# A change to a kernel

A Trainium2 kernel in raw Bass. Each change is traced through the code before it is run; then its result is given, and at the end why.

## The inputs

From the reference program:

~~~python
D_MODEL = 1024
BATCH = 1
SEQ = 512
DEPTH = 2
GRID_W = 64
CTX_LEN = 256
HEAD_DIM = 64
N_MIXERS = 4
GROUP_HEADS = D_MODEL // (N_MIXERS * HEAD_DIM)
GROUP_WIDTH = GROUP_HEADS * HEAD_DIM
KV_HEADS = GROUP_HEADS // 2
KV_WIDTH = KV_HEADS * HEAD_DIM
Q_BLOCK = 128
WINDOW = 128
ROPE_THETA = 10000.0
GLA_DK = HEAD_DIM // 2
GLA_KW = GROUP_HEADS * GLA_DK
GLA_GATE_RANK = 16
GLA_GATE_TAU = 16.0
GLA_CHUNK = 64
MLSTM_CHUNK = 64
D_FF = 4 * D_MODEL
N_MOD = 6
EPS = 1e-6
NEG = -1e30
IN_SPLITS = (GROUP_WIDTH, KV_WIDTH, KV_WIDTH,
             GROUP_WIDTH, KV_WIDTH, KV_WIDTH,
             GLA_KW, GLA_KW, GROUP_WIDTH, GROUP_WIDTH, 2 * GLA_GATE_RANK,
             GROUP_WIDTH, GROUP_WIDTH, GROUP_WIDTH, GROUP_WIDTH,
             2 * GROUP_HEADS, 2 * GROUP_HEADS)
IN_WIDTH = sum(IN_SPLITS)
kernel_name = 'hybrid_parallel_heads_dit_block'
_drawn_inputs = setup_inputs
def setup_inputs(seed: int = 0) -> dict:
    key = jax.random.key(seed)
    ks = jax.random.split(key, 24)
    f32 = jnp.float32
    nrm = lambda k, shape, s: jax.random.normal(k, shape, f32) * s
    D = D_MODEL
    return {
        'x': nrm(ks[0], (BATCH, SEQ, D), 1.0),
        'c': nrm(ks[1], (BATCH, D), 1.0),
        'ctx': nrm(ks[2], (BATCH, CTX_LEN, D), 1.0),
        'c_ctx': nrm(ks[3], (D,), 1.0),
        'w_mod': nrm(ks[4], (DEPTH, D, N_MOD * D), 0.5 * D ** -0.5),
        'b_mod': nrm(ks[5], (DEPTH, N_MOD * D), 0.02),
        'g_norm1': 1.0 + nrm(ks[6], (DEPTH, D), 0.02),
        'g_norm2': 1.0 + nrm(ks[7], (DEPTH, D), 0.02),
        'w_in': nrm(ks[8], (DEPTH, D, IN_WIDTH), D ** -0.5),
        'g_q_a': 1.0 + nrm(ks[9], (DEPTH, HEAD_DIM), 0.02),
        'g_k_a': 1.0 + nrm(ks[10], (DEPTH, HEAD_DIM), 0.02),
        'g_q_b': 1.0 + nrm(ks[11], (DEPTH, HEAD_DIM), 0.02),
        'g_k_b': 1.0 + nrm(ks[12], (DEPTH, HEAD_DIM), 0.02),
        'sink_b': nrm(ks[13], (DEPTH, GROUP_HEADS), 0.5),
        'w_gla_gate': nrm(ks[14], (DEPTH, 2, GLA_GATE_RANK, GLA_KW), GLA_GATE_RANK ** -0.5),
        'b_gla_gate': nrm(ks[15], (DEPTH, 2, GLA_KW), 0.1),
        'g_gla_out': 1.0 + nrm(ks[16], (DEPTH, HEAD_DIM), 0.02),
        'b_mlstm_i': nrm(ks[17], (DEPTH, 2, GROUP_HEADS), 0.1),
        'b_mlstm_f': 3.0 + nrm(ks[18], (DEPTH, 2, GROUP_HEADS), 0.5),
        'g_mlstm_out': 1.0 + nrm(ks[19], (DEPTH, HEAD_DIM), 0.02),
        'w_out': nrm(ks[20], (DEPTH, D, D), D ** -0.5),
        'w_mlp1': nrm(ks[21], (DEPTH, D, D_FF), D ** -0.5),
        'w_mlp2': nrm(ks[22], (DEPTH, D_FF, D), D_FF ** -0.5),
    }
def setup_inputs(seed=0):
    import zlib
    import numpy as np
    out = dict(_drawn_inputs(seed))
    spreads = {}
    factors = {'g_norm1': 6.718,
     'g_norm2': 4.381,
     'g_q_a': 8.0,
     'g_k_a': 8.0,
     'g_q_b': 8.0,
     'g_k_b': 8.0,
     'sink_b': 8.0,
     'b_gla_gate': 8.0,
     'g_gla_out': 8.0,
     'b_mlstm_i': 64.0,
     'g_mlstm_out': 64.0}
    for name, (base, spread) in spreads.items():
        noise = np.random.default_rng([zlib.crc32(name.encode()), seed]).standard_normal(out[name].shape)
        drawn = base * np.exp(spread * noise) if base else spread * noise
        out[name] = __import__('jax').numpy.asarray(drawn.astype(out[name].dtype))
    for name, factor in factors.items():
        out[name] = (out[name] * factor).astype(out[name].dtype)
    return out
~~~

## The kernel

This version passes the check below. Parts that the changes do not touch are left out, as marked.

~~~python
import numpy as np
import concourse.bass as bass
from concourse import mybir
F32 = mybir.dt.float32
F32R = mybir.dt.float32r
BF16 = mybir.dt.bfloat16
U8 = mybir.dt.uint8
ALU = mybir.AluOpType
ACT = mybir.ActivationFunctionType
AX_X = mybir.AxisListType.X
P = 128
D_MODEL = 1024
# ... lines 13 to 15 left out
DEPTH = 2
GRID_W = 64
HD = 64
KD = D_MODEL // P
# ... lines 20 to 27 left out
N_MOD = 6
WC = 256
MOD_SLOTS = N_MOD * D_MODEL // WC
IN_SLOTS = 12
# ... lines 32 to 36 left out
FIRST_MODS = 8
FEATS = 13
# ... lines 39 to 45 left out
C_IDENT, C_BLOCK, C_SWAP = 0, P, 2 * P
C_COS = 3 * P
C_SIN = C_COS + SEQ
C_SEL = C_SIN + SEQ
C_HM = C_SEL + 8
C_KEEP = C_HM + 8
# ... lines 52 to 55 left out
V_C = 0
V_CC = KD
# ... lines 58 to 63 left out
class Tally:
    def __init__(self):
        self.n = 0
        self.term = None
    def add(self, k=1):
        self.n += k
        return self.at(0)
    def at(self, back):
        v = self.n + back
        return v if self.term is None else self.term + v
    def enter(self, i, per):
        self.start, self.per = self.n, per
        if i is not None:
            self.term = i * per
    def leave(self, times):
        assert self.n - self.start == self.per, (self.n, self.start, self.per)
        self.n = self.start + self.per * times
        self.term = None
def build(nc, x_in, ctx_in, w_big, w_mod, vecs, consts, gla_gate, rows, out):
# ... lines 83 to 86 left out
    def keep(name, shape, dt=F32):
        size = int(np.prod(shape)) * {F32: 4, F32R: 4, BF16: 2, U8: 1}[dt]
        off = cur[0]
        cur[0] += (size + 31) // 32 * 32
        return place(name, off, shape, dt)
    xT = keep("xT", [KD, T])
    raw = [keep(f"raw{r}", [KD, WC]) for r in range(2)]
    w_hi = [keep(f"w_hi{r}", [KD, WC], F32R) for r in range(2)]
    w_lo = [keep(f"w_lo{r}", [KD, WC], F32R) for r in range(2)]
    cst = keep("cst", [C_KEEP])
    ones = keep("ones", [1])
    lmask = keep("lmask", [8, P], U8)
    ident_b = keep("ident_b", [P], BF16)
    m_left = keep("m_left", [P], BF16)
    m_right = keep("m_right", [P], BF16)
    p_after = keep("p_after", [P], BF16)
# ... lines 103 to 112 stand in the diff
    eps = keep("eps", [1])
    mx = keep("mx", [2])
    tbl = keep("tbl", [2])
    nb = keep("nb", [2, 4])
    se = keep("se", [2, 4])
    es = keep("es", [2, 4])
    psum_e = keep("psum_e", [2, 4])
    rs = keep("rs", [2, 4])
    dex = keep("dex", [2, TILES])
    mp = keep("mp", [TILES])
    mend = keep("mend", [TILES])
    dec = keep("dec", [TILES])
    dcb = keep("dcb", [4, TILES])
    col = keep("col", [TILES, 2, 4, 4])
    ident = cst[:, C_IDENT:C_IDENT + P]
    block = cst[:, C_BLOCK:C_BLOCK + P]
    swap = cst[:, C_SWAP:C_SWAP + P]
# ... lines 130 to 136 stand in the diff
    RU = RS + KD * TB
    RV = RU + 16 * TB
    END = RV + 6 * 260 * 4 + 6 * 256 * 4 + 6 * 512 * 4
# ... lines 140 to 143 left out
    SLOT = KD * WC * 4
    xin = [place(f"xin{j}", RU + j * D_MODEL * 4, [D_MODEL]) for j in range(TILES)]
    first_at = [RS + j * SLOT for j in range(3)] + [RU + (3 + j) * SLOT for j in range(3)] + [RH, RH + SLOT]
    first_mod = [place(f"first_mod{j}", a, [KD, WC]) for j, a in enumerate(first_at)]
    mod_rows = place("mod_rows", RV + 5 * T * 4, [FIRST_MODS * WC])
# ... lines 149 to 153 left out
    ft = [None] * FEATS
# ... lines 155 to 157 left out
    for i in range(6, FEATS):
# ... lines 159 to 206 left out
    ps = nc.alloc_psum_tensor("ps", [P, 4096], F32)
    def bank(b, a=0, n=512):
        return ps[:, b * 512 + a:b * 512 + a + n]
    def pair(g, a=0, n=1024):
        return bank(2 * (g % 2), a, n)
    S = {}
    def sem(name):
        if name not in S:
            S[name] = nc.alloc_semaphore(name)
        return S[name]
# ... lines 217 to 219 left out
        return ap.unsqueeze(2).to_broadcast([ap.shape[0], ap.shape[1], n])
    def mod_after(l, s):
# ... lines 222 to 227 stand in the diff
        b = (V_L if l == 0 else 0) + i
        return vcol[l][:, b:b + n]
    def att_units(l):
# ... lines 231 to 253 left out
    def n_q(l):
        return T if l < DEPTH - 1 else SEQ
    def token_tiles(l, s, m):
        if l == DEPTH - 1 and s in (GATE_SLOT, GATE_SLOT + 1):
# ... lines 258 to 264 left out
    with blk:
        @blk.sync
        def _(sp):
            sp.dma_start(vin[0:V_ALL, :], vecs[0:V_ALL, :]).then_inc(sem("c_landed"), 16)
            sp.dma_start(vin1[0:LV, :], vecs[V_ALL:V_ALL + LV, :]).then_inc(sem("c_landed"), 16)
            sp.dma_start(cst[:], consts[:, 0:C_KEEP]).then_inc(sem("c_landed"), 16)
            for j in range(TILES):
                src = x_in[cols(j), :] if j < LAT_TILES else ctx_in[cols(j - LAT_TILES), :]
                sp.dma_start(xin[j][:], src).then_inc(sem(f"x_landed{j}"), 16)
            mods = Tally()
            wts = Tally()
            def load_mod(idx):
# ... lines 277 to 286 stand in the diff
                wts.add()
            def wslot(n):
# ... lines 289 to 291 left out
            for j in range(FIRST_MODS):
                sp.dma_start(first_mod[j][:], mslot(j)).then_inc(sem(f"first_mod_landed{j}"), 16)
            sp.dma_start(cload[:], consts[:, C_KEEP:C_ALL]).then_inc(sem("masks_landed"), 16)
            load_w(wslot(0), 0)
            load_mod(mslot(FIRST_MODS))
            load_w(wslot(1), 1)
            for l in range(DEPTH):
                sp.dma_start(rowc[:], rows[l:l + 1, :].to_broadcast([P, rows.shape[1]])).then_inc(sem("lay_landed"), 16)
                sp.dma_start(wg[:], gla_gate[l]).then_inc(sem("lay_landed"), 16)
                w0 = l * LAYER_SLOTS
                for s in range(IN_SLOTS + OUT_SLOTS):
                    if mod_after(l, s) is not None and s > 0:
                        load_mod(mslot(mod_after(l, s)))
                    load_w(wslot(w0 + s + 2), w0 + s + 2)
                q0 = w0 + IN_SLOTS + OUT_SLOTS
                n_loop = QUARTERS if l < DEPTH - 1 else QUARTERS - 1
# ... lines 308 to 314 stand in the diff
                                     .rearrange("o p (k m) -> p (o k) m", k=KD))
                        load_w(w_big[bass.ds(i * 8 + (q0 + s + 2), 1)].rearrange("o p (k m) -> p (o k) m", k=KD),
                               q0 + s + 2)
                wts.leave(n_loop)
                mods.leave(n_loop)
                if l == DEPTH - 1:
                    for s in range(QW1 + QW2 - 2):
                        load_w(wslot(q0 + 8 * n_loop + s + 2), q0 + 8 * n_loop + s + 2)
                if l == 0:
                    sp.wait_ge(sem("x_done"), 8 * (1 + QUARTERS))
            for j in range(LAT_TILES):
                sp.wait_ge(sem("out_ready"), j + 1)
                sp.dma_start(out[cols(j), :], xout[j % 2][:]).then_inc(sem(f"out_stored{j % 2}"), 16)
            for r in range(2):
                sp.wait_ge(sem(f"out_stored{r}"), 16 * (LAT_TILES // 2))
        @blk.gpsimd
        def _(gp):
            def low(n, r, raw_r):
                gp.wait_ge(sem("hi_ready"), n)
                nc.gpsimd.tensor_tensor(w_lo[r][:], raw[raw_r][:], w_hi[r][:].bitcast(F32),
# ... lines 335 to 340 left out
            def T_(name):
                return c.setdefault(name, Tally())
# ... lines 343 to 388 left out
        def _(act):
# ... lines 390 to 392 left out
            def T_(name):
                return c.setdefault(name, Tally())
# ... lines 395 to 398 left out
            def split_hi(w, i=None, per=0):
# ... lines 400 to 409 left out
                nc.scalar.activation(w_hi[w % 2][:], raw[raw_of(w)][:], ACT.Copy).then_inc(sem("hi_ready"), 1)
# ... lines 411 to 415 left out
            own = Tally()
            def step(ins):
                ins.then_inc(sem("act_step"), 1)
                act.wait_ge(sem("act_step"), own.add())
# ... lines 420 to 633 left out
            def mlp_quarter(l, n_t, w0, i, last, norm_next=None):
# ... lines 635 to 638 left out
                for s in range(QW1 + QW2):
                    for m in range(2):
                        g = 2 * s + m
                        big.add()
                        if s < QW1:
                            act.wait_ge(sem("big_done"), big.at(0))
                            if g >= 2:
                                act.wait_ge(sem("sq2_ready"), T_("sq2").at(0))
# ... lines 647 to 654 left out
                    if not (last and s >= QW1 + QW2 - 2) and not (norm_next is not None and s == QW1 + QW2 - 1):
                        split_hi(w0 + s + 2, i)
                    if norm_next is not None and s >= QW1:
                        square(2 * (s - QW1) + 1, n_t, norm_next)
            x_total = 0
            for l in range(DEPTH):
# ... lines 661 to 677 left out
                for s in range(OUT_SLOTS):
                    big.add(2)
                    square(2 * s, n_t, x_total)
                    if s < OUT_SLOTS - 1:
                        split_hi(w0 + IN_SLOTS + s + 2)
                    square(2 * s + 1, n_t, x_total)
                norm(l, 2, n_t, x_total, split=w0 + IN_SLOTS + OUT_SLOTS + 1)
                n_loop = QUARTERS - 1
                q0 = w0 + IN_SLOTS + OUT_SLOTS
                with act.Fori(0, n_loop) as i:
                    big.enter(i, 16)
                    T_("sq2").enter(i, 8)
# ... lines 690 to 693 left out
                mlp_quarter(l, n_t, q0 + 8 * n_loop, None, l == DEPTH - 1, x_total if l < DEPTH - 1 else None)
        @blk.vector
        def _(dve):
            c = {}
            def T_(name):
                return c.setdefault(name, Tally())
            big = Tally()
            own = Tally()
            def step(ins):
                ins.then_inc(sem("dve_step"), 1)
                dve.wait_ge(sem("dve_step"), own.add())
            stage_n = [0]
            def stage_end():
                dve.drain().then_inc(sem("stage_done"), 1)
                stage_n[0] += 3
# ... lines 709 to 714 stand in the diff
            v.tensor_copy(vcol[0][:], bank(7, 0, V_ALL)).then_inc(sem("v_cols"), 1)
            dve.wait_ge(sem("v_cols"), 1)
# ... lines 717 to 724 stand in the diff
                v.tensor_copy(lmask[:], cload[:, 0:8 * P].rearrange("p (a b) -> p a b", a=8))
                v.tensor_copy(ident_b[:], ident)
# ... lines 727 to 731 left out
            mod_n = Tally()
            sum_n = Tally()
            def mod_out(l, s, i=None):
                dve.wait_ge(sem("mod_used"), mod_n.at(FIRST_MODS + 1))
                mod_n.add()
                if i is None:
                    a, b = modt[l][:, 4 * s:4 * s + 4], lvec(l, LV_BMOD + 2 * s, 2)
                else:
                    a = modt[l][:, bass.ds(i * (4 * Q_MODS) + 4 * s, 4)]
# ... lines 741 to 766 stand in the diff
                    if k >= 2:
                        dve.wait_ge(sem("acc_added"), T_("acc").n + k - 1)
# ... lines 769 to 773 left out
            def norm(l, which, n_t):
                mt = modt[l][:].rearrange("p (m c) -> p m c", c=2)
                m0 = 8 if which == 1 else 32
# ... lines 777 to 784 stand in the diff
                                    bc(lvec(0, LV_BMOD, 2 * FIRST_MODS), 2), ALU.add).then_inc(sem("mod_out"), 1)
                dve.wait_ge(sem("mod_out"), mod_n.at(1))
# ... lines 787 to 804 left out
            def in_proj(l):
                for s in range(IN_SLOTS):
# ... lines 807 to 814 stand in the diff
                            gate(l, 0)
                        if m == 0 and s == GATE_SLOT + 2:
                            gate(l, 1)
                        if g == FEATS:
                            continue
                        big.add()
                        if g < FEATS:
                            continue
                        dve.wait_ge(sem("big_done"), big.at(0))
# ... lines 824 to 827 left out
                        elif s == GATE_SLOT + 3:
                            dst = vc[:, j0:j0 + n, :]
                        elif s == GATE_SLOT + 4:
# ... lines 831 to 835 left out
                    if has_mod:
                        mod_out(0, mod_after(l, s))
                v.memset(vd1[:, :, :, 64:65], 1.0)
            def mlstm_gates(l, part):
# ... lines 840 to 843 left out
                if part == 0:
                    dve.wait_ge(sem("ft_ready"), FEATS * (l + 1))
# ... lines 846 to 852 left out
                elif part == 1:
# ... lines 854 to 856 left out
                    one = ones[64:68, 0:1].to_broadcast([4, P])
                    one1 = ones[96:100, 0:1].to_broadcast([4, P])
# ... lines 859 to 863 left out
                elif part in (2, 3):
# ... lines 865 to 898 left out
            def gate(l, which):
                nj = n_q(l) // P
                half = ro[:, 0:nj, which * 256:(which + 1) * 256]
# ... lines 902 to 907 left out
                v.tensor_tensor(half, half, gain, ALU.mult).then_inc(sem("gate_ready"), 1)
# ... lines 909 to 948 left out
            def log_decays(n):
# ... lines 950 to 954 left out
                if n in (3, 5):
                    d = (n - 3) // 2
                    dve.wait_ge(sem("softplus_ready"), T_("sp").add())
# ... lines 958 to 1006 left out
            def gla(l):
# ... lines 1008 to 1043 left out
                def merge(it):
# ... lines 1045 to 1047 left out
                    if it >= 1:
                        dve.wait_ge(sem("lev_merged"), T_("mm").n)
                    for t in range(nt):
                        k = T_("mm").n
                        dve.wait_ge(sem("lev_done"), T_("lev").n + T_("mm").add() - T_("mm0").n)
                        v.copy_predicated(sacc[:, t], lmask[:, li, :].unsqueeze(1).to_broadcast([P, 4, P]),
                                          bank(k % 4).rearrange("p (h t) -> p h t", h=4)).then_inc(sem("lev_merged"), 1)
# ... lines 1055 to 1067 left out
            def mlstm(l):
# ... lines 1069 to 1074 left out
                for s in range(TILES):
# ... lines 1076 to 1102 left out
                    for d in outs:
# ... lines 1104 to 1106 left out
                        intra = bank(4 + d, 0, 260).rearrange("p (h c) -> p h c", h=4)
# ... lines 1108 to 1145 left out
            def residual(l, n_t, k, ga):
                mt = modt[l][:].rearrange("p (m c) -> p m c", c=2)
                dve.wait_ge(sem("big_done"), big.add())
                v_ = T_("xd")
                for c_i, a, b in [(0, 0, SEQ)] + ([(1, SEQ, T)] if n_t == T else []):
                    ins = v.scalar_tensor_tensor(xT[:, k, a:b], pair(k, a, b - a), mt[:, ga + k, c_i:c_i + 1],
# ... lines 1152 to 1154 left out
            def mlp_quarter(l, n_t, i, norm_next=False):
# ... lines 1156 to 1158 left out
                                    hid_hi[:, m, 0:n_t].bitcast(F32), ALU.subtract).then_inc(sem("hid_ready"), 1)
                dve.wait_ge(sem("x_done"), T_("xd").at(0))
                for s in range(QW1 + QW2):
# ... lines 1162 to 1172 stand in the diff
                            if g >= 2:
                                dve.wait_ge(sem("hid_ready"), T_("hh2").at(0))
# ... lines 1175 to 1184 left out
                    if has_mod:
                        mod_out(1, s if i is not None else s + Q_MODS * (QUARTERS - 1), i)
            for l in range(DEPTH):
# ... lines 1188 to 1200 left out
                stage_end()
                finish(l)
# ... lines 1203 to 1210 stand in the diff
                        add_square(2 * s + m, n_t)
                    if has_mod:
                        mod_out(0, mod_after(l, IN_SLOTS + s))
# ... lines 1214 to 1221 stand in the diff
                    mlp_quarter(l, n_t, i)
                for t, per in looped:
                    t.leave(n_loop)
                mlp_quarter(l, n_t, None, norm_next=l < DEPTH - 1)
# ... lines 1226 to 1231 left out
        def _(pe):
            c = {}
            def T_(name):
                return c.setdefault(name, Tally())
            mm = nc.tensor.matmul
# ... lines 1237 to 1242 left out
            nc.tensor.transpose(bank(7, P, LV), vin1[0:LV, :], ident[0:LV, 0:LV])
            nc.tensor.transpose(bank(7, 0, V_ALL), vin[0:V_ALL, :], ident[0:V_ALL, 0:V_ALL]).then_inc(sem("v_trans"), 1)
            for j in range(TILES):
                pe.wait_ge(sem(f"x_landed{j}"), 16)
                if j >= 2:
                    pe.wait_ge(sem("x_in"), j - 1)
# ... lines 1249 to 1274 stand in the diff
                return ((w_hi[r], 0), (w_hi[r], 1), (w_lo[r], 0))
            def feature_pair(g, r, mov, n_t, ready):
                spans = [(0, SEQ)] + ([(SEQ, T)] if n_t == T else [])
                for k in range(KD):
                    pe.wait_ge(ready[0], ready[1] + k + 1)
                    for m in range(2):
                        for q, (w, hl) in enumerate(passes(r)):
                            for a, b in spans:
                                ins = mm(pair(g + m, a, b - a), w[:, k, m * P:(m + 1) * P], mov[hl][:, k, a:b],
# ... lines 1284 to 1286 left out
            def feature_group(g, r, m, mov, n_t, ready=None):
                spans = [(0, SEQ)] + ([(SEQ, T)] if n_t == T else [])
                for k in range(KD):
                    if ready is not None:
                        pe.wait_ge(ready[0], ready[1] + k + 1)
                    for q, (w, hl) in enumerate(passes(r)):
                        for a, b in spans:
                            ins = mm(pair(g, a, b - a), w[:, k, m * P:(m + 1) * P], mov[hl][:, k, a:b],
                                     start=(k == 0 and q == 0), stop=(k == KD - 1 and q == 2))
                ins.then_inc(sem("big_done"), 1)
            def norm_sum(n_t):
                pe.wait_ge(sem("acc_added"), T_("acc").add(KD - 1))
                all_ones = ones[:, 0:1].to_broadcast([P, P])
                ins = mm(bank(4), all_ones, tmp[2][:, 0:SEQ], start=True, stop=True)
                if n_t == T:
                    ins = mm(bank(5, 0, CTX), all_ones, tmp[2][:, SEQ:T], start=True, stop=True)
                ins.then_inc(sem("ms_ready"), 1)
            def gate_columns(q):
# ... lines 1305 to 1308 left out
                for j in range(TILES):
                    ins = nc.tensor.transpose(bank(4, j * P, P), (r1, r2)[q][:, cols(j)], ident)
                ins.then_inc(sem("r_trans"), 1)
                if q == 1:
                    for d in range(2):
                        for p_ in range(2):
                            for hf in range(2):
                                h = 4 * d + 2 * p_ + hf
                                a = 7 * 512 + (2 * d + p_) * TILES
                                ins = mm(ps[64 * hf:64 * hf + 64, a:a + TILES], sel[:, h:h + 1].to_broadcast([P, 64]),
                                         dec[:], start=True, stop=True)
                    ins.then_inc(sem("dec_done"), 1)
            def in_proj(l):
# ... lines 1322 to 1330 stand in the diff
                            pe.wait_ge(sem("ft_ready"), ft0 + min(g - 1, FEATS))
                        elif g > FEATS + 1:
                            n = g - FEATS - 2
# ... lines 1334 to 1337 left out
                        elif g == 1:
                            continue
                        elif g < FEATS:
# ... lines 1341 to 1346 stand in the diff
                                for k in range(KD):
                                    for q, (w, hl) in enumerate(passes(r)):
                                        ins = mm(pair(g, (j - j0) * 256, 256), (h_hi, h_lo)[hl][:, k, cols(j)],
# ... lines 1350 to 1357 stand in the diff
                    pe.wait_ge(sem("sqab_ready"), T_("sqab").add())
                    if i >= 2:
                        pe.wait_ge(sem("lnab_done"), T_("lnab").n + i - 1)
                    ins = mm(pair(i, 0, SEQ), block, rab[:, i, 0:SEQ], start=True, stop=True)
                    if n_q(l) == T or i not in Q_FEATS:
                        ins = mm(pair(i, SEQ, CTX), block, rab[:, i, SEQ:T], start=True, stop=True)
                    ins.then_inc(sem("msab_ready"), 1)
                def turn(i):
                    pe.wait_ge(sem("gswap_ready"), T_("gsw").add())
                    mm(bank(4 + i % 4), gswap[:], ft[i][:, 0:SEQ], start=True, stop=True).then_inc(sem("rot_done"), 1)
# ... lines 1368 to 1371 left out
                for d in range(2):
                    pe.wait_ge(sem("lnab_done"), T_("lnab").n + 5 + d)
                    pe.wait_ge(sem("lay_landed"), 32 * (l + 1))
                    mm(pair(d, 0, SEQ), wg[:, d, :], ft[12][:, 0:SEQ], start=True, stop=True)
                    mm(pair(d, SEQ, CTX), wg[:, d, :], ft[12][:, SEQ:T], start=True, stop=True)\
                        .then_inc(sem("pre_done"), 1)
                T_("lnab").add(6)
            def attention(l):
# ... lines 1380 to 1384 left out
                def scores(u):
# ... lines 1386 to 1393 left out
                    if lo < 512:
                        mm(pair(u, lo, 512 - lo), q, k_[:, keys[0] * P:keys[0] * P + 512 - lo], start=True,
                           stop=not masks)
                        for x_, (mk, at) in enumerate(masks):
                            mm(pair(u, at, P), ident_b[:], mk[:], start=False, stop=(x_ == len(masks) - 1))
                    mm(pair(u, 512, CTX), q, k_[:, SEQ:T], start=True, stop=True).then_inc(sem("sc_done"), 1)
                def transposes(u):
# ... lines 1401 to 1405 left out
                    for t in range(len(keys)):
                        ins = nc.tensor.transpose(bank(4, t * P, P), prob[u % 2][:, cols(t)], ident)
# ... lines 1408 to 1429 left out
            def gla(l):
# ... lines 1431 to 1445 left out
                for hf, (j0, nt) in enumerate(halves(l)):
                    for li in range(8):
# ... lines 1448 to 1451 left out
                        for t in range(nt):
# ... lines 1453 to 1456 left out
                            mm(bank(k % 4), kk, qbd[b][:, t], start=True, stop=True).then_inc(sem("lev_done"), 1)
                            T_("mm").add()
                    pe.wait_ge(sem("lev_merged"), T_("mg").n + T_("mm").n - T_("mm0").n)
# ... lines 1460 to 1477 left out
            def mlstm(l):
# ... lines 1479 to 1488 left out
                for s in range(TILES):
# ... lines 1490 to 1493 left out
                    for d in outs:
                        j = ORDER[d][s]
                        mk = (p_after, p_before)[d]
                        mm(bank(d), ident_b[:], mk[:].unsqueeze(1).to_broadcast([P, 4, P]), start=True, stop=False)
                        for h in range(4):
                            ins = mm(bank(d, h * P, P), sel[:, 4 * d + h:4 * d + h + 1].to_broadcast([P, P]),
# ... lines 1500 to 1503 left out
                        for p_ in range(2):
                            ins = mm(bank(2 + d, p_ * 256, 256), ft[10 + p_][:, cols(j)],
                                     qdb[:, 2 * p_:2 * p_ + 2, cols(j)], start=True, stop=True)
                        ins.then_inc(sem("qk_done"), 1)
                    if s < TILES - 1:
                        for d in range(2):
# ... lines 1510 to 1513 left out
                            for h in range(4):
                                hf = h % 2
                                a = d * 512 + (h // 2) * 65
                                ins = mm(ps[64 * hf:64 * hf + 64, a:a + 65], ktd[:, j, h * 64:h * 64 + 64],
# ... lines 1518 to 1521 left out
                    for d in outs:
# ... lines 1523 to 1528 left out
                        for h in range(4):
                            mm(bank(6 + d, h * 65, 65), qdb[:, h, cols(j)], cst_d[:, d, cur_, h // 2, :],
                               start=True, stop=True)
                        for h in range(4):
                            ins = mm(bank(4 + d, h * 65, 65), wb[s % 2][:, d, h, :], vd1[:, j, h, :],
# ... lines 1534 to 1536 left out
            def finish(l):
                nj = TILES if l == 0 else LAT_TILES
                lo0 = T_("ytl").n
                for j in range(nj):
# ... lines 1541 to 1543 left out
                    for k in range(KD):
                        ins = nc.tensor.transpose(pair(j, k * P, P), y[:, j, k * P:(k + 1) * P], ident)
                    ins.then_inc(sem("yt_done"), 1)
                T_("ytl").add(nj)
                pe.wait_ge(sem("yt_ready"), T_("ytl").n)
            def out_proj(l, n_t):
# ... lines 1550 to 1569 stand in the diff
                        elif g < 10:
                            pe.wait_ge(sem("relu_done"), T_("relu").at(g - 9 if s >= QW1 else -1))
                        else:
                            pe.wait_ge(sem("x_done"), T_("xd").at(-1))
                        if s < QW1:
                            if g == 0:
                                feature_pair(0, r, (h_hi, h_lo), n_t, (sem("h_ready"), T_("h").n - KD))
                            elif g >= 2:
                                feature_group(g, r, m, (h_hi, h_lo), n_t)
                            T_("relu").add()
                        else:
                            if g == 2 * QW1:
                                feature_group(g, r, m, (hid_hi, hid_lo), n_t, (sem("hid_ready"), T_("hid").at(0)))
                                T_("hid").add(8)
# ... lines 1584 to 1591 stand in the diff
                    pe.wait_ge(sem("cs_ready"), 1)
                    pe.wait_ge(sem("x_in"), TILES)
                    first_mods(0, 4)
                norm_sum(T)
                if l == 0:
                    first_mods(4, FIRST_MODS)
# ... lines 1598 to 1606 left out
                stage_end()
                finish(l)
                out_proj(l, n_t)
# ... lines 1610 to 1617 stand in the diff
                    mlp_quarter(l, n_t)
                for t, per in looped:
                    t.leave(n_loop)
                if l == DEPTH - 1:
                    mlp_quarter(l, n_t)
            pe.wait_ge(sem("x_done"), T_("xd").n)
            for j in range(LAT_TILES):
                if j >= 2:
                    pe.wait_ge(sem("out_ready"), j - 1)
                for k in range(KD):
                    ins = nc.tensor.transpose(pair(j, k * P, P), xT[:, k, cols(j)], ident)
                ins.then_inc(sem("out_trans"), 1)
def _slots(w, widths=WC):
    k, m = w.shape
    return w.reshape(k // P, P, m // widths, widths).transpose(2, 1, 0, 3).reshape(m // widths, P, -1)
def _in_columns():
# ... lines 1634 to 1636 left out
    at, c = {}, 0
    for n, w in names:
        at[n] = np.arange(c, c + w)
        c += w
    def q_pair(n, p):
        return np.concatenate([at[n][64 * p:64 * p + 64], at[n][64 * (p + 2):64 * (p + 2) + 64]])
    gates = -np.ones(P, dtype=np.int64)
    gates[0:4] = at["id"][0:4]
    gates[32:36] = at["id"][4:8]
    gates[16:32] = at["gc"][0:16]
    gates[48:64] = at["gc"][16:32]
    gates[64:68] = at["fd"][0:4]
    gates[96:100] = at["fd"][4:8]
    return np.concatenate([q_pair("qa", 0), q_pair("qa", 1), at["ka"], q_pair("qb", 0), q_pair("qb", 1), at["kb"],
                           at["qc"], at["kc"], at["qd"], at["kd"], gates, -np.ones(P, dtype=np.int64),
                           at["rc"], at["od"], at["va"], at["vb"], at["vc"], at["vd"]])
def _constants():
# ... lines 1654 to 1669 left out
    c[:, C_COS:C_COS + SEQ] = np.cos(ang).T[idx]
    c[:, C_SIN:C_SIN + SEQ] = np.sin(ang).T[idx]
# ... lines 1672 to 1678 stand in the diff
        same = (s_ // (2 * h)) == (t_ // (2 * h))
        c[:, C_LEVEL + (i + 1) * P:C_LEVEL + (i + 2) * P] = same & ((s_ // h) != (t_ // h))
# ... lines 1681 to 1683 left out
def kernel(**inputs):
# ... lines 1685 to 1688 left out
    slots, mods, vrows, gate, row_list = [], [], [a["c"][0].reshape(KD, P), a["c_ctx"].reshape(KD, P)], [], []
    for l in range(DEPTH):
        mods.append(_slots(a["w_mod"][l]))
# ... lines 1692 to 1710 left out
    arrays = {
        "x_in": a["x"][0], "ctx_in": a["ctx"][0], "w_big": np.concatenate(slots), "w_modl": np.concatenate(mods),
# ... lines 1713 to 1720 left out
~~~

## The check

Each version is built for the chip and then run in the instruction-level simulator with its race detector on. The run must end, and the outputs must be finite and agree with the reference within bounds. A version can fail by a data race, a semaphore race, a deadlock, NaN or inf, wrong values, a read of memory that it has not written, or a refusal by the build. The simulator fills memory that was never written with NaN and refuses most reads of bytes that still belong to an earlier tile.

## Change 1, to the kernel above

~~~diff
--- before.py
+++ after.py
@@ -103,10 +103,11 @@
     p_before = keep("p_before", [P], BF16)
     vcol = [keep("vcol0", [V_ALL]), keep("vcol1", [LV])]
     cs = keep("cs", [KD, 2])
+    csw = keep("csw", [KD, 32])
     modt = [keep(f"modt{l}", [2 * 48]) for l in range(DEPTH)]
     gs = keep("gs", [KD, 2])
     mod_acc_at = cur[0]
-    mod_acc = keep("mod_acc", [2, WC])
+    mod_acc = keep("mod_acc", [WC])
     wg = keep("wg", [2, P])
     rowc = keep("rowc", [4 + 2 * 256])
     nsink = keep("nsink", [4])
@@ -130,7 +131,8 @@
     cos = cst[:, C_COS:C_COS + SEQ]
     sin = cst[:, C_SIN:C_SIN + SEQ]
     sel = cst[:, C_SEL:C_SEL + 8]
-    hm8 = cst[:, C_HM:C_HM + 8]
+    hm8 = cst[:, C_HM:C_HM + 4]
+    row2 = cst[:, C_HM + 4:C_HM + 6]
     TB = T * 4
     RH = cur[0]
     RS = RH + KD * TB
@@ -222,6 +224,8 @@
         if l == 0 and s < IN_SLOTS + OUT_SLOTS:
             return FIRST_MODS + s
         return None
+    def mod_half(s):
+        return 0 if s in (0, FEATS // 2, IN_SLOTS - 1) else 1
     Q_MODS = MOD_SLOTS // QUARTERS
     N_W = DEPTH * LAYER_SLOTS
     def lvec(l, i, n=1):
@@ -277,10 +281,10 @@
                 if mods.term is not None or mods.n > 0:
                     sp.wait_ge(sem("mod_summed"), mods.at(0))
                 sp.dma_start(raw[1][:], idx).then_inc(sem("mod_landed"), 16)
-                mods.add(2)
+                mods.add()
             def load_w(idx, w):
                 if w == ONE_RAW:
-                    sp.wait_ge(sem("mod_summed"), 2 * (DEPTH * MOD_SLOTS - FIRST_MODS))
+                    sp.wait_ge(sem("mod_summed"), DEPTH * MOD_SLOTS - FIRST_MODS)
                 elif w > 0:
                     sp.wait_ge(sem("lo_ready"), wts.at(0 if w < ONE_RAW else -1))
                 sp.dma_start(raw[raw_of(w)][:], idx).then_inc(landed(w)[0], 16)
@@ -308,7 +312,7 @@
                 mods_per = Q_MODS if l == 0 else 0
                 with sp.Fori(0, n_loop) as i:
                     wts.enter(i, 8)
-                    mods.enter(i, 2 * mods_per)
+                    mods.enter(i, mods_per)
                     for s in range(QW1 + QW2):
                         if s < mods_per:
                             load_mod(w_mod[bass.ds(i * Q_MODS + (MOD_SLOTS + s), 1)]
@@ -709,6 +713,7 @@
                 dve.wait_ge(sem("stage_done"), stage_n[0])
             v = nc.vector
             v.memset(ones[:], 1.0)
+            v.memset(csw[:], 0.0).then_inc(sem("csw_zero"), 1)
             v.memset(eps[:], EPS).then_inc(sem("ones_ready"), 1)
             dve.wait_ge(sem("v_trans"), 1)
             v.tensor_copy(vcol[1][:], bank(7, P, LV))
@@ -717,8 +722,9 @@
             dve.wait_ge(sem("c_exp"), 1)
             step(v.tensor_scalar(cs[:], cs[:], 1.0, None, ALU.add))
             step(v.reciprocal(cs[:], cs[:]))
-            v.tensor_tensor(cs[:, :, 0], cs[:, :, 0], vcol[0][:, V_C:V_C + KD], ALU.mult)
-            v.tensor_tensor(cs[:, :, 1], cs[:, :, 1], vcol[0][:, V_CC:V_CC + KD], ALU.mult).then_inc(sem("cs_ready"), 1)
+            dve.wait_ge(sem("csw_zero"), 1)
+            v.tensor_tensor(csw[:, :, 0], cs[:, :, 0], vcol[0][:, V_C:V_C + KD], ALU.mult)
+            v.tensor_tensor(csw[:, :, 1], cs[:, :, 1], vcol[0][:, V_CC:V_CC + KD], ALU.mult).then_inc(sem("cs_ready"), 1)
             def make_masks():
                 dve.wait_ge(sem("masks_landed"), 16)
                 dve.wait_ge(sem("c_landed"), 48)
@@ -741,26 +747,11 @@
                     b = vcol[l][:, bass.ds(i * (2 * Q_MODS) + (LV_BMOD + 2 * s), 2)]
                 v.tensor_tensor(a.rearrange("p (m c) -> p m c", c=2), bank(6, 0, 4).rearrange("p (m c) -> p m c", c=2),
                                 bc(b, 2), ALU.add).then_inc(sem("mod_out"), 1)
-            def mod_sum(half):
-                if half == 0:
-                    dve.wait_ge(sem("mod_landed"), sum_n.at(1) * 16)
-                    dve.wait_ge(sem("mod_used"), sum_n.at(FIRST_MODS))
-                for k in range(4 * half, 4 * half + 4):
-                    for c_i in range(2):
-                        if k == 0:
-                            ins = v.tensor_scalar(mod_acc[:, c_i, :], raw[1][:, k, :], cs[:, k, c_i:c_i + 1], None,
-                                                  ALU.mult)
-                        else:
-                            dve.wait_ge(sem("dve_step"), own.at(0 if (k, c_i) == (KD - 1, 1) else -1))
-                            ins = v.scalar_tensor_tensor(mod_acc[:, c_i, :], raw[1][:, k, :], cs[:, k, c_i:c_i + 1],
-                                                         mod_acc[:, c_i, :], ALU.mult, ALU.add)
-                        if k < KD - 1:
-                            ins.then_inc(sem("dve_step"), 1)
-                            own.add()
-                        else:
-                            ins.then_inc(sem("mod_summed"), 1)
-                if half == 1:
-                    sum_n.add()
+            def mod_copy():
+                dve.wait_ge(sem("mod_summed"), sum_n.at(1))
+                dve.wait_ge(sem("mod_used"), sum_n.at(FIRST_MODS))
+                v.tensor_copy(mod_acc[:], bank(7, 256, WC)).then_inc(sem("mod_copied"), 1)
+                sum_n.add()
             def add_square(k, n_t):
                 if k > 0:
                     dve.wait_ge(sem("sq_ready"), T_("sq").n + k + 1)
@@ -777,8 +768,8 @@
                 if l == 0 and which == 1:
                     for r in range(2):
                         dve.wait_ge(sem("mod_used"), FIRST_MODS // 2 * (r + 1))
-                        v.tensor_copy(mod_rows[0:2, r * 1024:(r + 1) * 1024],
-                                      ps[0:2, r * 1024:(r + 1) * 1024]).then_inc(sem("mod_rows_ready"), 1)
+                        v.tensor_copy(mod_rows[:, r * 1024:(r + 1) * 1024],
+                                      ps[:, r * 1024:(r + 1) * 1024]).then_inc(sem("mod_rows_ready"), 1)
                     dve.wait_ge(sem("mod_cols"), 1)
                     v.tensor_tensor(modt[0][:, 0:4 * FIRST_MODS].rearrange("p (m c) -> p m c", c=2),
                                     bank(6, 0, 4 * FIRST_MODS).rearrange("p (m c) -> p m c", c=2),
@@ -807,8 +798,8 @@
                     has_mod = mod_after(l, s) is not None
                     for m in range(2):
                         g = 2 * s + m
-                        if has_mod:
-                            mod_sum(m)
+                        if has_mod and m == mod_half(s):
+                            mod_copy()
                         if m == 0 and s >= GATE_SLOT:
                             mlstm_gates(l, s - GATE_SLOT)
                         if m == 0 and s == GATE_SLOT + 1:
@@ -1162,11 +1153,8 @@
                     has_mod = l == 0 and s < Q_MODS
                     for m in range(2):
                         g = 2 * s + m
-                        if has_mod and s > 0:
-                            mod_sum(m)
-                        elif has_mod and m == 0:
-                            mod_sum(0)
-                            mod_sum(1)
+                        if has_mod and m == (1 if s > 0 else 0):
+                            mod_copy()
                         if s < QW1:
                             big.add()
                             dve.wait_ge(sem("relu_done"), T_("relu").add())
@@ -1203,8 +1191,8 @@
                 for s in range(OUT_SLOTS):
                     has_mod = mod_after(l, IN_SLOTS + s) is not None
                     for m in range(2):
-                        if has_mod:
-                            mod_sum(m)
+                        if has_mod and m == 1:
+                            mod_copy()
                         if s == 0 and m == 0:
                             dve.wait_ge(sem("mod_out"), mod_n.at(1))
                         residual(l, n_t, 2 * s + m, 16)
@@ -1214,8 +1202,7 @@
                 norm(l, 2, n_t)
                 n_loop = QUARTERS - 1
                 looped = [(big, 16), (T_("relu"), 8), (T_("hh2"), 8), (T_("xd"), 8),
-                          (mod_n, Q_MODS if l == 0 else 0), (sum_n, Q_MODS if l == 0 else 0),
-                          (own, Q_MODS * 2 * (KD - 1) if l == 0 else 0)]
+                          (mod_n, Q_MODS if l == 0 else 0), (sum_n, Q_MODS if l == 0 else 0)]
                 with dve.Fori(0, n_loop) as i:
                     for t, per in looped:
                         t.enter(i, per)
@@ -1249,26 +1236,30 @@
                 for k in range(KD):
                     ins = nc.tensor.transpose(pair(j, k * P, P), xin[j][:, k * P:(k + 1) * P], ident)
                 ins.then_inc(sem("x_trans"), 1)
-            mods, wts = Tally(), Tally()
+            mods, mods_in, wts = Tally(), Tally(), Tally()
+            def mod_rows_of(at, w):
+                for k in range(KD):
+                    g = k % 4
+                    ins = mm(ps[32 * g:32 * g + 32, at:at + WC], csw[:, k, :], w[:, k, :],
+                             start=(k < 4), stop=(k >= KD - 4))
+                return ins
             def first_mods(a, b):
                 for j in range(a, b):
                     pe.wait_ge(sem(f"first_mod_landed{j}"), 16)
-                    for k in range(KD):
-                        ins = mm(ps[0:2, j * WC:(j + 1) * WC], cs[:, k, :], first_mod[j][:, k, :],
-                                 start=(k == 0), stop=(k == KD - 1))
-                    ins.then_inc(sem("mod_used"), 1)
+                    mod_rows_of(j * WC, first_mod[j]).then_inc(sem("mod_used"), 1)
             def first_mods_columns():
                 pe.wait_ge(sem("mod_rows_ready"), 2)
                 for m in range(2 * FIRST_MODS):
-                    ins = nc.tensor.transpose(bank(6, 2 * m, 2), mod_rows[0:2, m * P:(m + 1) * P], ident[0:2, 0:2])
+                    ins = mm(bank(6, 2 * m, 2), mod_rows[:, m * P:(m + 1) * P], row2, start=True, stop=True)
                 ins.then_inc(sem("mod_cols"), 1)
-            def mod_slot():
-                pe.wait_ge(sem("mod_summed"), mods.add(2))
+            def mod_rows_sum():
+                pe.wait_ge(sem("mod_landed"), mods_in.add() * 16)
+                mod_rows_of(7 * 512 + 256, raw[1]).then_inc(sem("mod_summed"), 1)
+            def mod_columns():
+                pe.wait_ge(sem("mod_copied"), mods.add())
                 pe.wait_ge(sem("mod_out"), mods_out.add())
                 for m in range(2):
-                    for c_i in range(2):
-                        ins = mm(bank(6, 2 * m + c_i, 1), mod_acc[:, c_i, m * P:(m + 1) * P], ones[:, 0:1],
-                                 start=True, stop=True)
+                    ins = mm(bank(6, 2 * m, 2), mod_acc[:, m * P:(m + 1) * P], row2, start=True, stop=True)
                 ins.then_inc(sem("mod_used"), 1)
             mods_out = Tally()
             def passes(r):
@@ -1322,9 +1313,14 @@
                 ft0, vt0, h0 = T_("ft").n, T_("vt").n, T_("h").n
                 for s in range(IN_SLOTS):
                     r = wts.n % 2
+                    has_mod = mod_after(l, s) is not None
+                    if has_mod and mod_half(s) == 0:
+                        mod_rows_sum()
                     pe.wait_ge(sem("lo_ready"), wts.add())
                     for m in range(2):
                         g = 2 * s + m
+                        if m == 1 and has_mod and mod_half(s) == 1:
+                            mod_rows_sum()
                         if g == FEATS:
                             continue
                         if 2 <= g <= FEATS + 1:
@@ -1341,6 +1337,8 @@
                             feature_group(g, r, m, (h_hi, h_lo), n_q(l) if g in Q_FEATS else T)
                         else:
                             if s == IN_SLOTS - 1:
+                                if m == 1 and has_mod:
+                                    pe.wait_ge(sem("mod_copied"), mods.at(1))
                                 gate_columns(m)
                             j0, n = token_tiles(l, s, m)
                             for j in range(j0, j0 + n):
@@ -1350,8 +1348,8 @@
                                                  w[:, k, :], start=(k == 0 and q == 0),
                                                  stop=(k == KD - 1 and q == 2))
                             ins.then_inc(sem("big_done"), 1)
-                    if mod_after(l, s) is not None:
-                        mod_slot()
+                    if has_mod:
+                        mod_columns()
                 T_("ft").add(FEATS), T_("vt").add(10), T_("h").add(KD)
             def prep_ab(l):
                 def mean_squares(i):
@@ -1550,20 +1548,28 @@
                 for s in range(OUT_SLOTS):
                     r = wts.n % 2
                     pe.wait_ge(sem("lo_ready"), wts.add())
+                    has_mod = mod_after(l, IN_SLOTS + s) is not None
                     for m in range(2):
                         k = 2 * s + m
+                        if m == 1 and has_mod:
+                            mod_rows_sum()
                         if k >= 2:
                             pe.wait_ge(sem("x_done"), T_("xd").n - 1)
                         feature_group(k, r, m, (yT_hi, yT_lo), n_t)
                         T_("xd").add()
-                    if mod_after(l, IN_SLOTS + s) is not None:
-                        mod_slot()
+                    if has_mod:
+                        mod_columns()
             def mlp_quarter(l, n_t):
                 for s in range(QW1 + QW2):
                     r = s % 2
+                    has_mod = l == 0 and s < Q_MODS
+                    if has_mod and s == 0:
+                        mod_rows_sum()
                     pe.wait_ge(sem("lo_ready"), wts.add())
                     for m in range(2):
                         g = 2 * s + m
+                        if m == 1 and has_mod and s > 0:
+                            mod_rows_sum()
                         if g < 2:
                             if g == 0:
                                 pe.wait_ge(sem("x_done"), T_("xd").at(0))
@@ -1584,8 +1590,8 @@
                             else:
                                 feature_group(g, r, m, (hid_hi, hid_lo), n_t)
                             T_("xd").add()
-                    if l == 0 and s < Q_MODS:
-                        mod_slot()
+                    if has_mod:
+                        mod_columns()
             for l in range(DEPTH):
                 n_t = T if l == 0 else SEQ
                 if l == 0:
@@ -1610,8 +1616,8 @@
                 norm_sum(n_t)
                 T_("h").add(KD)
                 n_loop = QUARTERS if l < DEPTH - 1 else QUARTERS - 1
-                looped = [(wts, 8), (T_("relu"), 8), (T_("hid"), 8), (T_("xd"), 8), (mods, 2 * Q_MODS if l == 0 else 0),
-                          (mods_out, Q_MODS if l == 0 else 0)]
+                looped = [(wts, 8), (T_("relu"), 8), (T_("hid"), 8), (T_("xd"), 8), (mods, Q_MODS if l == 0 else 0),
+                          (mods_in, Q_MODS if l == 0 else 0), (mods_out, Q_MODS if l == 0 else 0)]
                 with pe.Fori(0, n_loop) as i:
                     for t, per in looped:
                         t.enter(i, per)
@@ -1672,7 +1678,9 @@
     for d in range(2):
         for h in range(4):
             c[32 * d + h, C_SEL + 4 * d + h] = 1.0
-            c[32 * h:32 * h + 32, C_HM + 4 * d + h] = 1.0
+            c[32 * h:32 * h + 32, C_HM + h] = 1.0
+    for i in range(2):
+        c[:, C_HM + 4 + i] = p % 32 == i
     s_, t_ = p[:, None], p[None, :]
     c[:, C_LEVEL:C_LEVEL + P] = np.eye(P)
     for i, h in enumerate(LEVELS):
~~~

### Trace

1. The diff, hunk by hunk.
- SBUF: `csw` [KD,32] is new, and `mod_acc` goes from [2,WC] to [WC].
- `hm8` shrinks to 4 columns, and `row2` is columns 4 and 5 of the same 8.
- `mod_half(s)` is new: 0 for s = 0, 6, 11, otherwise 1.
- SP: `mods` counts 1 per slot, and the ONE_RAW wait is 40.
- DVE start: `csw` is zeroed (`csw_zero`), then columns 0 and 1 are filled (`cs_ready`).
- DVE: `mod_sum` goes. `mod_copy` moves bank 7, columns 256:512, to `mod_acc` (`mod_copied`).
- DVE norm: `mod_rows` is copied on 128 partitions.
- DVE in_proj, mlp and out_proj call `mod_copy` once per slot, and `own` leaves `looped`.
- PE: `mod_rows_of`, `mod_rows_sum` and `mod_columns` are new; in_proj, out_proj and mlp call them. A wait precedes `gate_columns(1)`.
- Constants: four head masks and two `p % 32 == i` columns.

2. Space. `csw` takes 8*32*4 = 1024 bytes and `mod_acc` gives back 1024, so `wg` and everything after it keep their addresses. `mod_acc_at` itself moves up 1024. Does something placed there need 2048 bytes? It would now reach `wg`. The lines that use `mod_acc_at` are left out, so this stays open and does not carry the verdict.

3. `hm8`. Its users are left out too. The old columns 4..7 repeated 0..3, so a user of index h sees the same values. A user of all eight would not; no printed line shows one. C_KEEP stays C_HM+8, so `row2` arrives with `cst`.

4. Is `csw` complete before PE reads it? The memset increments `csw_zero`. DVE waits for it, then writes columns 0 and 1, the second write carrying `cs_ready`. VectorE is strict FIFO, and the increment sits on the later write. PE has `pe.wait_ge(sem("cs_ready"), 1)` before `first_mods(0, 4)`. The memset is before that through DVE's wait. All 32 columns are finite.

5. Arithmetic of `mod_rows_of`. k = 0..3 go to partitions 0, 32, 64, 96 with start; k = 4..7 to the same four without start and with stop. lhsT is [128,32], the moving operand [128,256] fp32, and the output 32 partitions by 256 columns in one bank. The Trainium skill's TensorE page allows output start partitions 0/32/64/96 as column tiles. Do four groups open in one bank destroy each other? The PSUM page says `first_mm` clears bits per bank and written quadrant, so each start touches only its own quadrant. In `first_mods`, j=1 clears bits over bank 0 after j=0 has finished; data stays. Partition 32g+i holds the partial sum of k=g and k=g+4 for condition i, and other rows hold zero. `row2` sums the partitions with p%32 == i, so `bank(6, 2 * m, 2)` gets [feature, condition], the layout `(m c)` that `mod_out` reads.

6. `mod_rows` on 128 partitions. All rows of `ps[:, r*1024:...]` were written by the four tiles, and DVE waits `mod_used` 4, then 8. Bytes: RV+15360 to RV+23552, below END at RV+24672. `first_mod` ends at RU+6*8192 = RV, so there is no overlap. Whatever shared those bytes at the same time would normally have met partitions 0:2 before as well.

7. `raw[1]` lifetime. The removed DVE wait on `mod_landed` goes with the removed read. PE now has `mods_in.add() * 16`. The last matmul increments `mod_summed`, and matmuls complete in order. SP waits `mods.at(0)` before the next load: 0 loads ask nothing, then 1, 2, up to 15 for in and out slots, then 16+6i+s in the loop. The total is 16+24 = 40, equal to DEPTH*MOD_SLOTS-FIRST_MODS = 48-8.

8. Bank 7 and `mod_acc` reuse. First slot: `mod_summed` 1, DVE waits 1 and `mod_used` 8, copies, `mod_copied` 1; PE waits 1 and `mod_out` 1, reads `mod_acc`, `mod_used` 9. Second copy: DVE waits `mod_used` 9, so `mod_acc` is free. PE's second `mod_rows_sum` follows its own `mod_copied` wait, so bank 7 is free. Bank 7 at the start held the transposes read into `vcol`; the copy of `vcol[0]` is behind `v_cols` and ahead of `cs_ready`.

9. Does another PE write meet DVE's read of bank 7? `gate_columns(1)` writes bank 7 at s=11. `mod_half(11)` is 0, so that slot's sum precedes m=0. PE then waits `mods.at(1)`: eleven slots are done, so the value is 12, which is this slot's copy. That closes the bank conflict. Attention-side uses of banks 4+i%4 and mlstm's bank 6+d come after `mod_columns` of s=11. The next sum is in out_proj at s=0, m=1, behind `stage_end` and `finish`.

10. Can the new waits form a cycle? Slot 6: PE waits for load 7 of the mods before `lo_ready`. SP issues it after `load_w` 7, which waits `lo_ready` 7, the split of w6. That needs `w_hi[0]` free after slot 4, already past. Slot 11: load after `load_w` 12, needing the split of w11 after slot 9. DVE copies first thing in slot 11, ahead of `mlstm_gates`, and needs no `gate_columns(1)`. Middle slots: PE sums before the m=1 group; DVE copies before it waits for that group. Slot s=0 of a quarter: SP's `load_mod` follows `load_w` q0+8i+1, waiting on the split of q0+8i, which needs PE's groups of two slots earlier, already past. PE's sum precedes the pair; DVE copies at m=0 before waiting on `relu_done`. No cycle appears.

11. Loop tallies. PE `mods`, `mods_in` and `mods_out` each add 6 per quarter in layer 0 and 0 in layer 1. SP adds 6. DVE `mod_n` and `sum_n` add 6. The removed `own` entry was 6*2*7 = 84, exactly what `mod_sum` added, so no other step in the loop loses its term. The assertion in `leave` holds.

12. Operands. `mod_copy` is a VectorE read of PSUM in fp32 into SBUF. `row2` is [128,2] fp32 and `mod_acc` [128,128] fp32, both in SBUF at partition 0. Each output stays inside one bank.

13. Weighing. No printed line gives a fault. The riskiest new access is the sum in bank 7 next to `gate_columns(1)`, closed by `pe.wait_ge(sem("mod_copied"), mods.at(1))`. What stays open is in lines left out: users of `mod_acc_at` and of `hm8`. The forecast is that the version passes.

Verdict before the run: it passes the check (chance of passing: 80 in 100).

### Result

The version passed the check. It also gave the right result on a Trainium2 chip.

## Why change 1 passed

A near version deadlocked:

~~~text
DeadlockException: Deadlock detected!
simulate(): machine quiescent with 10 timeline(s) still parked — deadlock:
  Core 0: PE waits for DVE, DVE waits for PE.
  The program has branches, so an instruction said to be still to come may never run.
  Core 0: PE is stuck at I-7073 (EventSemaphore, just before kernel.py:1301): mod_copied (Sem202) is 11 and must be >= 12. DVE I-3009 (TensorCopy, kernel.py:753) would add 1, but comes 4 instructions after I-3002, where DVE is stuck; 16 more instructions would add to it.
[cut]
~~~

From that version to this one:

~~~diff
--- before.py
+++ after.py
@@ -226,5 +226,5 @@
         return None
     def mod_half(s):
-        return 0 if s in (0, FEATS // 2) else 1
+        return 0 if s in (0, FEATS // 2, IN_SLOTS - 1) else 1
     Q_MODS = MOD_SLOTS // QUARTERS
     N_W = DEPTH * LAYER_SLOTS
~~~

The tightest place is the last input slot, s = 11. `mod_copy` on DVE reads bank 7, where `mod_rows_sum` left the slot's sum, and the second half of `gate_columns` writes the same bank, so PE holds `gate_columns(1)` behind `pe.wait_ge(sem("mod_copied"), mods.at(1))`, which there is 12. That wait is safe only if DVE can make its twelfth copy without anything `gate_columns(1)` produces.

`mod_half` returns 0 for `IN_SLOTS - 1`. DVE therefore runs `mod_copy()` at m = 0, ahead of `mlstm_gates(l, s - GATE_SLOT)`. PE runs `mod_rows_sum()` before both halves, so the copy's input is on its way.

The near version returned 1 there. DVE met the slot's m = 0 work before its copy. PE had already issued the m = 0 group, and stood in m = 1 with "mod_copied (Sem202) is 11 and must be >= 12". The copy was 4 instructions beyond the DVE instruction that was stuck on PE. The message does not name that second semaphore. It is likely `r_trans` or `dec_done`, which `gate_columns(1)` increments, awaited in the `mlstm_gates` lines left out.

The rule comes from the code and the message: a wait placed before a producer must not depend on an engine that needs that producer first.

The trace in hindsight. The forecast was right. Step 10 decided it, with "DVE copies first thing in slot 11, ahead of `mlstm_gates`, and needs no `gate_columns(1)`"; step 9 supplied the value 12 and the bank 7 conflict that the wait closes. The trace did not say what the other order would do.

Step 8 is false in one phrase: "the copy of `vcol[0]` is behind `v_cols`". That copy increments `v_cols`, and DVE waits for it afterwards.

Steps 2 and 3 were left open on unseen users of `mod_acc_at` and `hm8`; the pass in the simulator and the right result on the chip show no harm from either in these runs. Step 6 rested partly on a guess about what shares the `mod_rows` bytes.

To carry over. When a wait is put in front of a PE step to protect a shared PSUM bank, check that the engine which must satisfy it does so before its own first wait for that PE step's results, especially in the slot where the order differs from the rest.
